# A change to a kernel

A Trainium2 kernel in raw Bass. Each change is traced through the code before it is run; then its result is given, and at the end why.

## The inputs

From the reference program:

~~~python
D_MODEL = 1024
BATCH = 1
SEQ = 512
DEPTH = 1
GRID_W = 64
HEAD_DIM = 64
ATTN_WIDTH = D_MODEL // 2
N_ATTN_HEADS = ATTN_WIDTH // HEAD_DIM
N_KV_HEADS = N_ATTN_HEADS // 4
KV_WIDTH = N_KV_HEADS * HEAD_DIM
SSM_WIDTH = D_MODEL // 2
SSM_HEAD_DIM = 64
SSM_HEADS = SSM_WIDTH // SSM_HEAD_DIM
SSM_GROUPS = 2
SSM_STATE = 128
SSM_CHUNK = 128
CONV_K = 5
XBC_WIDTH = SSM_WIDTH + 2 * SSM_GROUPS * SSM_STATE
D_MIX = ATTN_WIDTH + SSM_WIDTH
IN_SPLITS = (ATTN_WIDTH,
             ATTN_WIDTH + KV_WIDTH,
             ATTN_WIDTH + 2 * KV_WIDTH,
             ATTN_WIDTH + 2 * KV_WIDTH + SSM_WIDTH,
             ATTN_WIDTH + 2 * KV_WIDTH + SSM_WIDTH + XBC_WIDTH)
IN_WIDTH = IN_SPLITS[-1] + 2 * SSM_HEADS
Q_BLOCK = 128
ROPE_THETA = 10000.0
ROPE_AXIS_DIM = HEAD_DIM // 2
N_EXPERTS = 32
TOP_K = 4
D_EXPERT = D_MODEL
SWIGLU_LIMIT = 7.0
SWIGLU_ALPHA = 1.702
MOE_BLOCK = 128
EPS = 1e-6
kernel_name = "hymba_ssd_axial_gqa_moe_encoder"
_drawn_inputs = setup_inputs
def setup_inputs(seed: int = 0) -> dict:
    key = jax.random.key(seed)
    ks = jax.random.split(key, 24)
    f32 = jnp.float32
    nrm = lambda k, shape, s: jax.random.normal(k, shape, f32) * s
    gain = lambda k, shape: 1.0 + 0.02 * jax.random.normal(k, shape, f32)
    dt0 = jnp.exp(jax.random.uniform(ks[7], (DEPTH, 2, SSM_HEADS), f32) * (math.log(0.1) - math.log(0.001)) + math.log(0.001))
    return {
        "x": nrm(ks[0], (BATCH, SEQ, D_MODEL), 1.0),
        "norm_mix": gain(ks[1], (DEPTH, D_MODEL)),
        "w_in": nrm(ks[2], (DEPTH, D_MODEL, IN_WIDTH), D_MODEL ** -0.5),
        "q_norm": gain(ks[3], (DEPTH, HEAD_DIM)),
        "k_norm": gain(ks[4], (DEPTH, HEAD_DIM)),
        "conv_w": nrm(ks[5], (DEPTH, CONV_K, XBC_WIDTH), CONV_K ** -0.5),
        "conv_b": nrm(ks[6], (DEPTH, XBC_WIDTH), 0.02),
        "dt_bias": dt0 + jnp.log(-jnp.expm1(-dt0)),
        "a_log": jnp.log(jax.random.uniform(ks[8], (DEPTH, 2, SSM_HEADS), f32, 1.0, 16.0)),
        "d_skip": gain(ks[9], (DEPTH, SSM_HEADS)),
        "ssm_norm": gain(ks[10], (DEPTH, SSM_WIDTH)),
        "attn_norm": gain(ks[11], (DEPTH, ATTN_WIDTH)),
        "w_out": nrm(ks[12], (DEPTH, D_MIX, D_MODEL), D_MIX ** -0.5),
        "norm_ffn": gain(ks[13], (DEPTH, D_MODEL)),
        "w_router": nrm(ks[14], (DEPTH, D_MODEL, N_EXPERTS), D_MODEL ** -0.5),
        "b_router": nrm(ks[15], (DEPTH, N_EXPERTS), 0.01),
        "w_gate": nrm(ks[16], (DEPTH, N_EXPERTS, D_MODEL, D_EXPERT), D_MODEL ** -0.5),
        "b_gate": nrm(ks[17], (DEPTH, N_EXPERTS, D_EXPERT), 0.01),
        "w_up": nrm(ks[18], (DEPTH, N_EXPERTS, D_MODEL, D_EXPERT), D_MODEL ** -0.5),
        "b_up": nrm(ks[19], (DEPTH, N_EXPERTS, D_EXPERT), 0.01),
        "w_down": nrm(ks[20], (DEPTH, N_EXPERTS, D_EXPERT, D_MODEL), D_EXPERT ** -0.5),
        "b_down": nrm(ks[21], (DEPTH, N_EXPERTS, D_MODEL), 0.01),
    }
def setup_inputs(seed=0):
    import zlib
    import numpy as np
    out = dict(_drawn_inputs(seed))
    spreads = {}
    factors = {'d_skip': 13.317, 'b_router': 2.782, 'b_gate': 8.0, 'b_up': 24.381, 'b_down': 8.0}
    for name, (base, spread) in spreads.items():
        noise = np.random.default_rng([zlib.crc32(name.encode()), seed]).standard_normal(out[name].shape)
        drawn = base * np.exp(spread * noise) if base else spread * noise
        out[name] = __import__('jax').numpy.asarray(drawn.astype(out[name].dtype))
    for name, factor in factors.items():
        out[name] = (out[name] * factor).astype(out[name].dtype)
    return out
~~~

## The kernel

This version passes the check below. Parts that the changes do not touch are left out, as marked.

~~~python
import concourse.bass as bass
from concourse import mybir
from collections import namedtuple
from contextlib import ExitStack
import numpy as np
F32 = mybir.dt.float32
F32R = mybir.dt.float32r
I32 = mybir.dt.int32
U32 = mybir.dt.uint32
ALU = mybir.AluOpType
ACT = mybir.ActivationFunctionType
AX = mybir.AxisListType
P = 128
SEQ, DM = 512, 1024
NT = SEQ // P
KT = DM // P
HD = 64
NH, NKV = 8, 2
SH, SG, SN = 8, 2, 128
HPG = SH // SG
AW = NH * HD
KVW = NKV * HD
SW = SH * HD
GW = SW // SG
# ... lines 25 to 29 left out
INW = DT0 + 2 * SH
CT = XBC // P
NE, TOPK = 32, 4
# ... lines 33 to 40 left out
SLOT = 4096
# ... lines 42 to 49 left out
FIXED = 2
# ... lines 51 to 71 left out
VISITS, AT = visits()
NV = len(VISITS)
# ... lines 74 to 106 left out
    return out + [(2, NE - 1, r) for r in range(PIECES)]
TURNING = turning_uses()
# ... lines 109 to 115 stand in the diff
C_GM = C_REP + P
C_EPS = C_GM + MAX_GROUPS
C_ROW = C_EPS + 1
# ... lines 119 to 124 left out
C_TOK = C_KROW + NE
C_FOLD = C_TOK + NT
# ... lines 127 to 129 left out
def constants():
# ... lines 131 to 155 left out
    first = np.maximum(FIXED - row, 0) * f(1 << 15) - row
# ... lines 157 to 161 left out
def units():
# ... lines 163 to 170 left out
    for c in range(NT):
        u += decay_units(c + 1) + [f"yd{c}"] + [f"sf{c}"] * (c < NT - 1) + [f"sb{c}"] * (c > 0)
    for s in range(STEPS):
        if s < NPAIR:
# ... lines 175 to 185 stand in the diff
def decay_units(c):
# ... lines 187 to 196 stand in the diff
    with ctx:
        def sem(name):
            return ctx.enter_context(nc.semaphore(name))
        big = ctx.enter_context(nc.sbuf_tensor("ring", [P, 8 * SLOT], F32))
        ring, rows = big[:, 0:6 * SLOT], big[:, 6 * SLOT:8 * SLOT]
# ... lines 202 to 204 left out
        def take(n):
            at[0] += n
            assert at[0] <= REST, at[0]
            return rest[:, at[0] - n:at[0]]
        def cut(ap, *sizes):
            names = "abcd"[:len(sizes)]
            return ap.rearrange(f"p ({' '.join(names)}) -> p {' '.join(names)}", **dict(zip(names, sizes)))
        const = take(C_END)
        c_le, c_ge, c_gt, c_lt, ident, ones, iota = (const[:, n * P:(n + 1) * P] for n in range(7))
        cos_t = cut(const[:, C_COS:C_SIN], NT, HD)
        sin_t = cut(const[:, C_SIN:C_END], NT, HD)
        eps_c, row_c, tok_c = const[:, C_EPS:C_EPS + 1], const[:, C_ROW:C_ROW + 1], const[:, C_TOK:C_FOLD]
        one_c = ones[:, 0:1]
# ... lines 218 to 222 left out
        dtb, alog, dsk = take(2 * SH), take(2 * SH), take(SH)
# ... lines 224 to 227 left out
        pc_att, pc_ssm, pc_ffn = pcol[:, 56:60], pcol[:, 60:64], pcol[:, 64:72]
        hTm = cut(rows[:, 0:SLOT], KT, SEQ)
# ... lines 230 to 236 left out
        probsT = [cut(xsb_w[:, 2048 + n * 512:2560 + n * 512], NT, P) for n in range(4)]
        xc_w = take(CT * SEQ)
        xc = cut(xc_w, CT, SEQ)
        zs_w = take(NT * SW)
        zs = cut(zs_w, NT, SW)
        vs_w = take(NT * KVW)
        vs = cut(vs_w, NT, KVW)
# ... lines 244 to 250 left out
        xs = cut(xs_w, NT, SW)
# ... lines 252 to 256 left out
        ytmp = [xpad_w[:, n * 512:n * 512 + 512] for n in range(2)]
        QKW = (NH + NKV) * HD
        qk_w = take(3 * QKW + 2 * KVW)
# ... lines 260 to 273 stand in the diff
        nmx = take(NT); ws = cut(take(NT * TOPK), NT, TOPK); wsum = take(NT); wrec = take(NT)
        items_f = cut(take(2 * IW), 2, IW)
        expert_i, over_i = take(NE), take(IW)
# ... lines 277 to 302 left out
        w_in = cut(ring[:, 0:KT * INW], KT, INW)
        x1 = cut(ring[:, SLOT:2 * SLOT], NT, DM)
        prev_w = ring[:, 2 * SLOT:2 * SLOT + 3072]
# ... lines 306 to 320 stand in the diff
        bank = [pair[n // 2][:, n % 2 * 512:n % 2 * 512 + 512] for n in range(8)]
        RINGB = 7
        order = units()
        where = {u: divmod(n, RINGB) for n, u in enumerate(order)}
# ... lines 325 to 327 left out
        def wait_full(eng, u):
            turn, b = where[u]
            eng.wait_ge(psum_full[b], turn + 1)
            return bank[b]
        def freed(ins, u):
            ins.then_inc(psum_free[where[u][1]], 1)
        def wait_taken(eng, u):
            turn, b = where[u]
            eng.wait_ge(psum_free[b], turn + 1)
# ... lines 337 to 343 stand in the diff
        s_conv, s_sgx, s_xc = sem("conv_ready"), sem("conv_sigmoid"), sem("xc_ready")
        s_dta, s_dtl, s_da = sem("dt_abs"), sem("dt_log"), sem("da_ready")
        s_sm, s_g = sem("scaled_mask"), sem("decay_ready")
        s_xdt, s_prev = sem("xdt_ready"), sem("prev_ready")
        s_qss, s_qrs, s_rot = sem("qk_copied"), sem("qk_rstd"), sem("qk_rotated")
        s_qsq = sem("qk_squares")
        s_zsig = sem("z_sigmoid")
# ... lines 351 to 358 stand in the diff
        s_wrg = sem("router_gained")
        s_key, s_prm, s_ovf = sem("keys_compared"), sem("order_columns"), sem("overflow_columns")
# ... lines 361 to 371 left out
        s_sgin, s_sg, s_act_, s_y, s_scat = (sem("gate_clamped"), sem("gate_sigmoid"), sem("act_ready"),
                                             sem("y_ready"), sem("scattered"))
        s_dvo, s_done, s_moves = sem("overflow_chain"), sem("overflow_done"), sem("pool_moves")
        w_in_d = d["w_in"][0].rearrange("(k p) n -> p k n", p=P)
        w_out_d = d["w_out"][0].rearrange("(k p) n -> p k n", p=P)
        x_d = d["x"][0].rearrange("(t p) n -> t p n", p=P)
        out_d = out[0]
        hn_d = hn
# ... lines 380 to 382 left out
        def over(ap, k):
            return ap.unsqueeze(2).to_broadcast([P, ap.shape[1], k])
# ... lines 385 to 389 left out
        BIASES = ("b_gate", "b_up", "b_down")
# ... lines 391 to 395 left out
        scattered = [sum(VISITS[w][1] for w in range(v)) for v in range(NV + 1)]
# ... lines 397 to 476 left out
        def _(sp):
            def load(n, e):
                m, j, r = STREAM[n]
                turn, slot = at_piece[m, j, r]
                if turn:
                    piece_used(sp, n - NRING)
                sp.dma_start(pieces[slot], piece_source(m, e, r)).then_inc(s_raw[slot], 16)
            sp.dma_start(const, d["const"]).then_inc(s_const, 16)
            for t in range(NT):
                sp.dma_start(xsb[:, t, :], x_d[t]).then_inc(s_x[t], 16)
            for name, r0, n in (("norm_mix", 0, 8), ("conv_b", 8, 8), ("conv_w", 16, 40),
                                ("attn_norm", 56, 4), ("ssm_norm", 60, 4), ("norm_ffn", 64, 8)):
                src = d[name][0]
                if name == "conv_w":
                    src = src.rearrange("k (c p) -> (k c) p", p=P)
                else:
                    src = src.rearrange("(c p) -> c p", p=P)
# ... lines 494 to 499 stand in the diff
                                     (dsk, d["d_skip"][0]), (brow, d["b_router"][0]),
# ... lines 501 to 537 stand in the diff
                m, j, r = STREAM[n]
                if j not in held:
                    if j == FIXED:
                        sp.wait_ge(s_tab, 1)
                    held[j] = position_expert(sp, j)
                load(n, held[j])
            sp.wait_ge(s_over, 1)
            def over_loads(q):
                sp.wait_ge(s_done, q + 1)
                e = over_expert(sp, q)
                for m in range(3):
                    src = d[BIASES[m]][0, e]
                    for k in range(NQ):
                        sp.dma_start(bias_x[k * TOK:(k + 1) * TOK, m * QW:(m + 1) * QW],
                                     bc(src[k * QW:(k + 1) * QW], TOK)).then_inc(s_bover, 16)
# ... lines 553 to 558 left out
        def _(pool):
# ... lines 560 to 562 left out
            for c in range(NT):
                for di, mask in enumerate((c_gt, c_lt)):
                    for g in range(SG):
# ... lines 566 to 570 left out
                        nc.gpsimd.tensor_tensor(
                            out=sm[k % 2], in0=times(mask, HPG),
                            in1=over(da[:, c, di * SH + g * HPG:di * SH + (g + 1) * HPG], P),
# ... lines 574 to 583 stand in the diff
            p = nc.gpsimd
            p.tensor_copy(payload[:, :, :, 0], over(tok_c, NE)).then_inc(s_pay, 1)
            pool.wait_ge(s_hst, 16 * NT)
            def gather(vi):
# ... lines 588 to 590 left out
                if not isinstance(vi.n, int):
                    pool.sem_inc(s_moves, 1)
# ... lines 593 to 617 left out
            pool.wait_ge(s_ost, 16 * NT)
            for j in range(NE + 1):
                if j + 2 < NE:
                    for vi in visit_at[j + 2]:
                        gather(vi)
# ... lines 623 to 638 stand in the diff
            def link(ins):
                chain[0] += 1
                ins.then_inc(s_act, 1)
                act.wait_ge(s_act, chain[0])
            def rms(out, ss, n):
                link(nc.scalar.activation(out, ss, ACT.Ln, scale=1.0 / n, bias=eps_c))
                return nc.scalar.activation(out, out, ACT.Exp, scale=-0.5)
# ... lines 646 to 651 left out
            rms(rstd, ssq, DM).then_inc(s_rstd, 1)
# ... lines 653 to 671 left out
            def copy_out(u, dst, n=512):
                ps = wait_full(act, u)
                src = ps[:, 0:n]
                if len(dst.shape) == 3:
                    src = cut(src, dst.shape[1], dst.shape[2])
                freed(nc.scalar.activation(dst, src, ACT.Copy), u)
# ... lines 678 to 723 left out
            copy_out("z1", zs[:, 1, :])
            copy_out("z2", zs[:, 2, :])
            copy_out("z3", zs[:, 3, :])
# ... lines 727 to 741 stand in the diff
                        wait_full(act, f"p{s - 2}b")
                    for h in range(2):
                        ps = wait_full(act, f"s{s}{'ab'[h]}")
                        head = s % 4 * 2 + h
                        freed(nc.scalar.activation(probs[s % 2 * 2 + h], ps[:, :], ACT.Exp, scale=HD ** -0.5,
                                                   bias=nb[s % 2][:, h:h + 1],
                                                   accum_out=sums[:, s // 4 % 2, head:head + 1]), f"s{s}{'ab'[h]}")
                if 1 <= s <= NPAIR:
                    n = s - 1
                    if n >= 2:
# ... lines 752 to 772 stand in the diff
                    if t:
                        wait_full(act, f"lg{t - 1}")
                        act.wait_ge(s_hst, 16 * t)
# ... lines 776 to 781 left out
                    rms(nrs[:, 2, t:t + 1], nss[:, 2, t:t + 1], DM).then_inc(s_x1n, 1)
            act.wait_ge(s_h, NT)
            act.dma_start(hn_d[(NT - 1) * P:NT * P, :], hrw).then_inc(s_hst, 16)
# ... lines 785 to 809 left out
            def weigh(vi):
                wait_unit_taken(act, vi.units[2])
                for g in range(vi.G):
                    y = yrow_b[vi.b][:, g * QW:(g + 1) * QW]
                    ins = nc.scalar.activation(y, y, ACT.Copy, scale=wv[vi.ring][:, g:g + 1])
                ins.then_inc(s_y, 1)
# ... lines 816 to 839 left out
        def _(dve):
            v = nc.vector
            chain = [0]
            def link(ins):
                chain[0] += 1
                ins.then_inc(s_dve, 1)
                dve.wait_ge(s_dve, chain[0])
            def tt(out, a, b, op=ALU.mult):
                return v.tensor_tensor(out=out, in0=a, in1=b, op=op)
# ... lines 849 to 883 left out
            for n, ch in enumerate(CHANNELS):
# ... lines 885 to 888 left out
                for j in range(1, CONV):
                    ins = v.scalar_tensor_tensor(out=acc, in0=xpad[:, n % 2, j:j + SEQ],
# ... lines 891 to 919 left out
            def by_head(ap):
                return cut(ap, SH, HD)
# ... lines 922 to 969 left out
            for c in range(NT):
# ... lines 971 to 997 stand in the diff
                v.tensor_reduce(out=msk[:, t, :], in_=chosen[:, t, :, :].rearrange("p k e -> p e k"), axis=AX.X,
                                op=ALU.add).then_inc(s_cnt, 1)
            def weigh(t):
                dve.wait_ge(s_rte, t + 1)
                link(v.reciprocal(wrec[:, t:t + 1], wsum[:, t:t + 1]))
                link(v.tensor_scalar(out=ws[:, t, :], in0=ws[:, t, :], scalar1=wrec[:, t:t + 1], scalar2=None,
                                     op0=ALU.mult))
                link(tt(weighed[:, t, :, :], chosen[:, t, :, :], over(ws[:, t, :], NE)))
                link(v.tensor_reduce(out=payload[:, t, :, 1], in_=weighed[:, t, :, :].rearrange("p k e -> p e k"),
                                     axis=AX.X, op=ALU.add))
# ... lines 1008 to 1010 left out
            def onehot_tiles(vi, e, tiles):
                c = vi.G * TOK
                buf = cut((onehot_x if vi.off else onehot)[:, 0:NT * c], NT, c)
                for t in tiles:
                    v.tensor_scalar(out=buf[:, t, :], in0=iota[:, 0:c], scalar1=vi.off + 1.0,
                                    scalar2=posm[:, t, bass.ds(e, 1)], op0=ALU.add, op1=ALU.is_equal)
            for s in range(STEPS):
                if s < NPAIR:
                    if s >= 2:
                        wait_taken(dve, f"s{s - 2}b")
                    for h in range(2):
                        ps = wait_full(dve, f"s{s}{'ab'[h]}")
                        ins = v.reduce_max(nb[s % 2][:, h:h + 1], ps[:, :], AX.X)
                    link(ins)
                    v.tensor_scalar(out=nb[s % 2], in0=nb[s % 2], scalar1=-HD ** -0.5, scalar2=None,
                                    op0=ALU.mult).then_inc(s_nb, 1)
                if 1 <= s <= NPAIR:
                    n = s - 1
                    if n >= 2:
# ... lines 1030 to 1080 stand in the diff
                    if t == 0:
# ... lines 1082 to 1089 stand in the diff
                    wait_taken(dve, f"lg{t}")
                    link(v.max(m8[:, t, :], lg[:, t, :]))
                    v.tensor_scalar(out=nmx[:, t:t + 1], in0=m8[:, t, 0:1], scalar1=-1.0, scalar2=None,
                                    op0=ALU.mult).then_inc(s_rt, 1)
# ... lines 1094 to 1272 left out
        def _(pe):
            T = nc.tensor
            def begin(u):
                turn, b = where[u]
                if turn:
                    pe.wait_ge(psum_free[b], turn)
                return bank[b]
            def end(ins, u):
                ins.then_inc(psum_full[where[u][1]], 1)
            def transposes(u, ins_):
                ps = begin(u)
                for n, a in enumerate(ins_):
                    k = a.shape[0]
                    last = T.transpose(ps[:, n * P:n * P + k], a, ident[0:k, 0:k])
                end(last, u)
# ... lines 1288 to 1316 left out
            def project(u, t, a, b, src=None, w=None):
                src, w = (hTm, w_in) if src is None else (src, w)
                ps = begin(u)
                for k in range(KT):
                    last = T.matmul(ps[:, 0:b - a], src[:, k, t * P:(t + 1) * P], w[:, k, a:b],
                                    start=(k == 0), stop=(k == KT - 1))
                end(last, u)
# ... lines 1324 to 1394 left out
            def attend(p):
                i, j = divmod(p, 4)
                if i and j == 0:
# ... lines 1398 to 1410 stand in the diff
                for t in range(NT - 1):
                    for k in range(t + 1):
                        last = T.matmul(ps[:, t * NE:(t + 1) * NE], ones if k < t else c_lt, msk[:, k, :],
                                        start=(k == 0), stop=(k == t))
                end(last, "cue")
            for t in range(NT):
                wait_taken(pe, f"tk{t}")
            for s in range(STEPS):
                if s < NPAIR:
                    i, j = divmod(s, 4)
                    pss = [begin(f"s{s}{h}") for h in "ab"]
                    for h in range(2):
                        r = slice(h * HD, (h + 1) * HD)
                        end(T.matmul(pss[h][:, :], qT[r, j, i * P:(i + 1) * P], kT[r, 2 * j // (NH // NKV), :],
                                     start=True, stop=True), f"s{s}{'ab'[h]}")
                if 1 <= s <= NPAIR:
                    for h in range(2):
# ... lines 1428 to 1437 stand in the diff
                            ps = begin(f"{name}{c}")
                            for g in range(SG):
# ... lines 1440 to 1473 stand in the diff
                    for k in range(KT):
                        if k == KT // 2:
                            wait_taken(pe, f"th{t}b")
# ... lines 1477 to 1629 left out
def kernel(**inputs):
# ... lines 1631 to 1640 left out
    hn = nc.dram_tensor("normed_rows", (SEQ, DM), F32, kind="Internal").ap()
# ... lines 1642 to 1644 left out
~~~

## The check

Each version is built for the chip and then run in the instruction-level simulator with its race detector on. The run must end, and the outputs must be finite and agree with the reference within bounds. A version can fail by a data race, a semaphore race, a deadlock, NaN or inf, wrong values, a read of memory that it has not written, or a refusal by the build. The simulator fills memory that was never written with NaN and refuses most reads of bytes that still belong to an earlier tile.

## Change 1, to the kernel above

~~~diff
--- before.py
+++ after.py
@@ -109,7 +109,7 @@
 UNITS = product_units()
 STREAM = weight_stream()
 SETS = 3
-RING_AT = (0, 1, 16, 4, 5, 14, 15, 6, 7, 8, 9, 12, 13, 2, 3, 10, 11)
+RING_AT = (0, 1, 12, 13, 16, 4, 5, 6, 7, 8, 2, 14, 15, 10, 11, 3, 9)
 OVER_USES = [("d", 0), ("r", 0), ("x", 0), ("x", 1), ("a", 0), ("a", 1)]
 C_LE, C_GE, C_GT, C_LT, C_ID, C_ONE, C_IOTA = (n * P for n in range(7))
 C_REP = 7 * P
@@ -175,11 +175,18 @@
             u += [f"s{s}a", f"s{s}b"]
         if 1 <= s <= NPAIR:
             u += [f"p{s - 1}a", f"p{s - 1}b"]
-        if s % 4 == 3 and s < NPAIR:
-            u += [f"yf{s // 4}"] * (s // 4 > 0) + [f"yb{s // 4}"] * (s // 4 < NT - 1)
-        for first, names in ((TM, ("tm{}a", "tm{}b")), (OP, ("op{}a", "op{}b", "th{}a")), (TH, ("th{}b",)), (LG, ("lg{}",))):
-            if turn_at(s, first) is not None:
-                t = turn_at(s, first)
+        if turn_at(s, RS, 4) is not None:
+            u += [f"rs{turn_at(s, RS, 4)}"]
+        if turn_at(s, TS, 2) is not None:
+            u += [f"ts{turn_at(s, TS, 2)}"]
+        if turn_at(s, YO, 2) is not None:
+            i = turn_at(s, YO, 2)
+            u += [f"yf{i}"] * (i > 0) + [f"yb{i}"] * (i < NT - 1)
+        if turn_at(s, OS, 2) is not None:
+            u += [f"os{turn_at(s, OS, 2)}{h}" for h in "ab"]
+        for first, names in ((OP, ("an{}", "op{}a", "op{}b", "th{}a")), (TH, ("th{}b",)), (LG, ("lg{}",))):
+            if turn_at(s, first, 4) is not None:
+                t = turn_at(s, first, 4)
                 for name in names:
                     u += ["cue"] * (name == "op{}b" and t == NT - 1) + [name.format(t)]
     return u + ["cum", "cnt", "cnc", "rnk", "prm"]
@@ -187,10 +194,11 @@
     return [f"cb{c}"] + [f"sg{c}{d}{g}" for d in "fb" for g in range(SG)] if c < NT else []
 CHANNELS = (6, 7, 4, 5, 0, 1, 2, 3)
 NPAIR = NT * NH // 2
-TM, OP, TH, LG = 7, 8, 9, 10
+YO, TS, OS = 1, 3, 5
+RS, OP, TH, LG = 5, 6, 7, 8
 STEPS = LG + 4 * (NT - 1) + 1
-def turn_at(s, first):
-    t, r = divmod(s - first, 4)
+def turn_at(s, first, every):
+    t, r = divmod(s - first, every)
     return t if r == 0 and 0 <= t < NT else None
 def hybrid_layer(nc, d, out, hn):
     ctx = ExitStack()
@@ -260,14 +268,19 @@
         qk, qk2, qk3 = (qk_w[:, n * QKW:(n + 1) * QKW] for n in range(3))
         dtT = qk2[:, 0:SEQ]
         kd = cut(qk_w[:, 3 * QKW:], NKV, 2, HD)
-        mixa, mixs, junk = (qk_w[:, n * 512:n * 512 + 512] for n in range(3))
+        mixs = [qk_w[:, n * 512:n * 512 + 512] for n in range(2)]
+        junk = qk_w[:, 1024:1536]
+        wr = cut(qk_w[:, 3 * QKW:], KT, NE)
+        mixaT = [cut(xc_w[:, n * 512:n * 512 + 512], NH // 2, P) for n in range(2)]
+        rsT, sqT = (xc_w[:, n * 512:n * 512 + 512] for n in (2, 3))
+        mixsT = [cut(xc_w[:, n * 512:n * 512 + 512], SH // 2, P) for n in (4, 5)]
         ssq = take(NT); rstd = take(NT)
         dt_w = take(4 * NT * 16)
         dtr, dta, dtv, da = (cut(dt_w[:, n * NT * 16:(n + 1) * NT * 16], NT, 16) for n in range(4))
         ex = cut(take(NT * 48), NT, 48)
         qss = take(10); qrs = take(10)
         nb = [take(2) for _ in range(2)]
-        sums = cut(take(2 * NH), 2, NH); rsum = take(NH)
+        sums = cut(take(2 * NH), 2, NH)
         nss = cut(take(3 * 8), 3, 8); nrs = cut(take(3 * 8), 3, 8)
         lg = cut(take(NT * NE), NT, NE)
         m8 = cut(take(NT * 8), NT, 8); ix8 = cut(take(NT * 8), NT, 8); ixf = cut(take(NT * 8), NT, 8)
@@ -306,15 +319,15 @@
         prevf = {c: prev_w[:, (c - 1) * 512:c * 512] for c in (1, 2, 3)}
         prevb = {c: prev_w[:, 1536 + c * 512:2048 + c * 512] for c in (0, 1, 2)}
         ydsb = cut(ring[:, 2 * SLOT + 3072:2 * SLOT + 5120], NT, SW)
-        w_out = cut(ring[:, 13312:21504], KT, DM)
-        ta = ring[:, 21504:23552]
-        xn = cut(ta, 2, DM)
+        w_out_s = cut(ring[:, 7 * 2048:9 * 2048], KT // 2, DM)
+        ta = ring[:, 9 * 2048:10 * 2048]
+        w_out_a = cut(ring[:, 10 * 2048:12 * 2048], KT // 2, DM)
+        xn = cut(xc_w[:, 0:2 * DM], 2, DM)
         xd = [[w[:, n * 512:n * 512 + 512] for n in range(4)] for w in (ta, rows[:, 0:2048])]
         hrw = ta[:, 0:DM]
         hrT = cut(ta[:, DM:2 * DM], KT, P)
-        sgx = [ring[:, 23552 + n * 512:24064 + n * 512] for n in range(2)]
-        cbm = cut(ring[:, 23552:24064], 2, SG * P)
-        wr = cut(ring[:, 24064:24064 + KT * NE], KT, NE)
+        sgx = [ring[:, KT * INW + n * 512:KT * INW + n * 512 + 512] for n in range(2)]
+        cbm = cut(ytmp[0], 2, SG * P)
         praw = hTm[:, 0, 0:P]
         junkx = qT.rearrange("p a b -> p (a b)")[:, 0:DM]
         pair = [ctx.enter_context(nc.psum_tensor(f"pair{n}", [P, 1024], F32)) for n in range(4)]
@@ -337,7 +350,7 @@
         s_const, s_par, s_rows = sem("const_in"), sem("par_in"), sem("rows_in")
         s_x = [sem(f"x{t}_in") for t in range(NT)]
         s_win = [sem(f"w_in{n}_in") for n in range(3)]
-        s_wout, s_wr, s_gffn = sem("w_out_in"), sem("w_router_in"), sem("gain_ffn_in")
+        s_woa, s_wos, s_wr, s_gffn = sem("w_out_attn_in"), sem("w_out_ssd_in"), sem("w_router_in"), sem("gain_ffn_in")
         s_xr = [sem(f"x{t}_again") for t in range(NT)]
         s_rstd, s_xn, s_pad0 = sem("rstd_ready"), sem("xn_ready"), sem("pads_zeroed")
         s_act, s_dve = sem("act_chain"), sem("dve_chain")
@@ -351,8 +364,9 @@
         s_nb = sem("row_max")
         s_of, s_ofree = sem("attn_full"), sem("attn_taken")
         s_ys, s_yn = sem("ssd_rows"), sem("ssd_rstd")
-        s_an = sem("attn_rstd")
-        s_mixa, s_mixs = sem("mix_attn"), sem("mix_ssd")
+        s_an, s_sq = sem("attn_rstd"), sem("attn_squares")
+        s_rs, s_mixs = sem("sums_inverted"), sem("mix_ssd")
+        s_skip, s_y0, s_zg, s_wog = sem("skip_scaled"), sem("skip_added"), sem("z_gated"), sem("w_out_gained")
         s_x1n, s_h = sem("x1_rstd"), sem("h_ready")
         s_hst, s_ost = sem("h_stored"), sem("x1_stored")
         s_rt, s_rte, s_cnt = sem("logit_max"), sem("weights_exp"), sem("mask_ready")
@@ -494,6 +508,8 @@
                 sp.dma_start(praw[r0:r0 + n, :], src).then_inc(s_par, 16)
             for n, (a, b) in enumerate(((XBC0, INW), (0, Z0), (Z0, XBC0))):
                 sp.dma_start(w_in[:, :, a:b], w_in_d[:, :, a:b]).then_inc(s_win[n], 16)
+                if n == 2:
+                    sp.dma_start(w_out_a, w_out_d[:, 0:KT // 2, :]).then_inc(s_woa, 16)
                 if n == 0:
                     for dst, src in ((dtb, d["dt_bias"][0].rearrange("a h -> (a h)")),
                                      (alog, d["a_log"][0].rearrange("a h -> (a h)")),
@@ -501,37 +517,53 @@
                                      (qk[:, 0:HD], d["q_norm"][0]), (qk[:, HD:2 * HD], d["k_norm"][0])):
                         sp.dma_start(dst, bc(src)).then_inc(s_rows, 16)
             wait_full(sp, f"z{NT - 1}")
+            sp.dma_start(w_out_s, w_out_d[:, KT // 2:KT, :]).then_inc(s_wos, 16)
             for t in range(NT):
                 sp.dma_start(x1[:, t, :], x_d[t]).then_inc(s_xr[t], 16)
-            sp.dma_start(w_out, w_out_d).then_inc(s_wout, 16)
+            wait_full(sp, f"tk{NT - 1}")
             sp.dma_start(wr, d["w_router"][0].rearrange("(k p) n -> p k n", p=P)).then_inc(s_wr, 16)
             load(0, 0)
             load(1, 0)
+            wait_full(sp, f"yd{NT - 1}")
             wait_full(sp, f"sb{NT - 1}")
             sp.dma_start(gffn, bc(d["norm_ffn"][0])).then_inc(s_gffn, 16)
-            for t in range(NT):
-                if t == NT - 1:
-                    sp.wait_ge(s_ys, NT)
-                    wait_full(sp, f"yf{NT - 1}")
-                    for n in (2, 3, 4):
-                        load(n, 0)
-                    wait_full(sp, f"p{NPAIR - 1}b")
-                    load(5, 0)
-                    sp.wait_ge(s_of, NPAIR)
-                    load(6, 0)
+            load(2, 0)
+            load(3, 0)
+            def store(t):
                 wait_taken(sp, f"op{t}a")
                 wait_taken(sp, f"op{t}b")
                 sp.dma_start(out_d[t * P:(t + 1) * P, :], x1[:, t, :]).then_inc(s_ost, 16)
-                if t == NT - 1:
-                    for n in range(7, 13):
-                        load(n, STREAM[n][1])
-                if t < NT - 1:
-                    sp.wait_ge(s_h, t + 1)
-                    sp.dma_start(hn_d[t * P:(t + 1) * P, :], hrw).then_inc(s_hst, 16)
+            def store_normed(t):
+                sp.wait_ge(s_h, t + 1)
+                sp.dma_start(hn_d[t * P:(t + 1) * P, :], hrw).then_inc(s_hst, 16)
+            store(0)
+            store_normed(0)
+            sp.wait_ge(s_y0, NT)
+            load(4, 0)
+            sp.wait_ge(s_ys, NT)
+            wait_full(sp, f"yf{NT - 1}")
+            for n in (5, 6, 7):
+                load(n, 0)
+            store(1)
+            store_normed(1)
+            wait_full(sp, f"os{NT - 1}b")
+            for n in (8, 9):
+                load(n, STREAM[n][1])
+            sp.wait_ge(s_ost, 16 * 2)
+            load(10, STREAM[10][1])
+            store(2)
+            store_normed(2)
+            wait_full(sp, f"p{NPAIR - 1}b")
+            load(11, STREAM[11][1])
+            sp.wait_ge(s_of, NPAIR)
+            load(12, STREAM[12][1])
+            store(NT - 1)
+            for n in (13, 14):
+                load(n, STREAM[n][1])
             sp.wait_ge(s_ost, 16 * NT)
             sp.wait_ge(s_hst, 16 * NT)
             wait_full(sp, f"lg{NT - 1}")
-            for n in (13, 14, 15, 16):
+            for n in (15, 16):
                 load(n, STREAM[n][1])
             held = {}
             for n in range(NRING, len(STREAM)):
@@ -574,10 +606,24 @@
                             op=ALU.mult).then_inc(s_sm, 1)
                         k += 1
             wait_taken(pool, "par")
+            pool.wait_ge(s_woa, 16)
+            for n in range(KT // 2):
+                nc.gpsimd.tensor_tensor(out=w_out_a[:, n, :], in0=w_out_a[:, n, :],
+                                        in1=pc_att[:, n:n + 1].to_broadcast([P, DM]), op=ALU.mult).then_inc(s_wog, 1)
+            pool.wait_ge(s_xdt, NT)
+            for c in range(NT):
+                nc.gpsimd.tensor_tensor(out=cut(xs[:, c, :], SH, HD), in0=cut(xs[:, c, :], SH, HD), in1=over(dsk, HD),
+                                        op=ALU.mult).then_inc(s_skip, 1)
+            for c in range(NT):
+                wait_taken(pool, f"yd{c}")
+                pool.wait_ge(s_skip, c + 1)
+                nc.gpsimd.tensor_tensor(out=ydsb[:, c, :], in0=ydsb[:, c, :], in1=xs[:, c, :], op=ALU.add).then_inc(s_y0, 1)
+                pool.wait_ge(s_zsig, c + 1)
+                nc.gpsimd.tensor_tensor(out=zs[:, c, :], in0=zs[:, c, :], in1=xc[:, c, :], op=ALU.mult).then_inc(s_zg, 1)
             pool.wait_ge(s_wr, 16)
             nc.gpsimd.tensor_tensor(out=wr, in0=wr, in1=over(pc_ffn, NE), op=ALU.mult).then_inc(s_wrg, 1)
             wait_full(pool, f"yf{NT - 1}")
-            pool.wait_ge(s_ys, NT)
+            wait_full(pool, f"os{NT - 1}b")
             nc.gpsimd.memset(xc_w[:, 2 * DM:4 * DM], 0.0).then_inc(s_zero, 1)
             pool.wait_ge(s_zero, 1)
             pool.wait_ge(s_of, NPAIR)
@@ -623,16 +669,16 @@
                 if j:
                     for vi in visit_at[j - 1]:
                         scatter(vi)
-            pool.wait_ge(s_scat, 16 * scattered[NV])
-            pool.sem_inc(s_done, 1)
             pool.wait_ge(s_over, 1)
             def over_rows(q):
                 vi = over_visit(q)
+                pool.wait_ge(s_scat, vi.scattered * 16)
+                pool.sem_inc(s_done, 1)
                 gather(vi)
                 scatter(vi)
                 pool.wait_ge(s_scat, (vi.scattered + MAX_GROUPS) * 16)
-                pool.sem_inc(s_done, 1)
             overflow(pool, over_rows)
+            pool.wait_ge(s_scat, 16 * scattered[NV])
         @block.scalar
         def _(act):
             chain = [0]
@@ -727,15 +773,22 @@
             take_heads(3)
             for c in range(NT):
                 decays(c + 1)
+                if c == NT - 1:
+                    for n in range(NT):
+                        nc.scalar.activation(xc[:, n, :], zs[:, n, :], ACT.Sigmoid).then_inc(s_zsig, 1)
                 copy_out(f"yd{c}", ydsb[:, c, :])
-            for c in range(NT):
-                nc.scalar.activation(xc[:, c, :], zs[:, c, :], ACT.Sigmoid).then_inc(s_zsig, 1)
             def weights(t):
                 act.wait_ge(s_rt, t + 1)
                 nc.scalar.activation(ws[:, t, :], m8[:, t, 0:TOPK], ACT.Exp, bias=nmx[:, t:t + 1],
                                      accum_out=wsum[:, t:t + 1]).then_inc(s_rte, 1)
             nc.scalar.preload_act_table_set(LN_AND_EXP)
             for s in range(STEPS):
+                if turn_at(s, OP, 4) is not None:
+                    i = turn_at(s, OP, 4)
+                    act.wait_ge(s_ofree, i + 1)
+                    if i:
+                        wait_full(act, f"an{i - 1}")
+                    nc.scalar.activation(sqT, mixaT[i % 2].rearrange("p a b -> p (a b)"), ACT.Square).then_inc(s_sq, 1)
                 if s < NPAIR:
                     act.wait_ge(s_nb, s + 1)
                     if s >= 2:
@@ -752,21 +805,25 @@
                         act.wait_ge(s_of, n - 1)
                     ps = wait_full(act, f"p{n}a")
                     freed(nc.scalar.activation(probsT[n % 2 * 2], cut(ps[:, :], NT, P), ACT.Copy), f"p{n}a")
-                if turn_at(s, 5) is not None:
-                    i = turn_at(s, 5)
-                    act.wait_ge(s_ofree, i + 1)
-                    link(nc.scalar.activation(junk, mixa, ACT.Square, accum_out=nss[:, 0, i:i + 1]))
-                    rms(nrs[:, 0, i:i + 1], nss[:, 0, i:i + 1], AW).then_inc(s_an, 1)
-                if turn_at(s, 3) is not None:
-                    i = turn_at(s, 3)
+                if turn_at(s, RS, 4) is not None:
+                    i = turn_at(s, RS, 4)
+                    if i:
+                        act.wait_ge(s_ofree, i)
+                    copy_out(f"rs{i}", rsT)
+                if turn_at(s, YO + 1, 2) is not None:
+                    i = turn_at(s, YO + 1, 2)
                     act.wait_ge(s_ys, i + 1)
                     for g in range(SG):
                         col = i * SG + g
-                        link(nc.scalar.activation(junk[:, 0:GW], mixs[:, g * GW:(g + 1) * GW], ACT.Square,
+                        link(nc.scalar.activation(junk[:, 0:GW], mixs[i % 2][:, g * GW:(g + 1) * GW], ACT.Square,
                                                   accum_out=nss[:, 1, col:col + 1]))
                     rms(nrs[:, 1, i * SG:(i + 1) * SG], nss[:, 1, i * SG:(i + 1) * SG], GW).then_inc(s_yn, 1)
-                if turn_at(s, OP) is not None:
-                    t = turn_at(s, OP)
+                if turn_at(s, OP, 4) is not None:
+                    t = turn_at(s, OP, 4)
+                    ps = wait_full(act, f"an{t}")
+                    freed(nc.scalar.activation(nrs[:, 0, t:t + 1], ps[:, 0:1], ACT.Ln, scale=1.0 / AW, bias=eps_c), f"an{t}")
+                    wait_taken(act, f"an{t}")
+                    nc.scalar.activation(nrs[:, 0, t:t + 1], nrs[:, 0, t:t + 1], ACT.Exp, scale=-0.5).then_inc(s_an, 1)
                     if t == NT - 1:
                         for c in range(t):
                             weights(c)
@@ -971,27 +1028,28 @@
                 if c < NT - 1:
                     chunk(c + 1)
                 states(c)
-            link(tt(by_head(ytmp[0]), by_head(prevb[2]), over(ex[:, 2, 40:48], HD)))
-            link(tt(prevb[1], prevb[1], ytmp[0], ALU.add))
-            link(tt(by_head(ytmp[0]), by_head(prevb[1]), over(ex[:, 1, 40:48], HD)))
-            tt(prevb[0], prevb[0], ytmp[0], ALU.add).then_inc(s_prev, 1)
-            dve.wait_ge(s_prev, 1)
+            def carry_back():
+                link(tt(by_head(ytmp[0]), by_head(prevb[2]), over(ex[:, 2, 40:48], HD)))
+                link(tt(prevb[1], prevb[1], ytmp[0], ALU.add))
+                link(tt(by_head(ytmp[0]), by_head(prevb[1]), over(ex[:, 1, 40:48], HD)))
+                tt(prevb[0], prevb[0], ytmp[0], ALU.add).then_inc(s_prev, 1)
+                dve.wait_ge(s_prev, 1)
             def combine(i):
-                dve.wait_ge(s_zsig, i + 1)
-                link(tt(zs[:, i, :], zs[:, i, :], xc[:, i, :]))
-                link(tt(by_head(ytmp[0]), by_head(xs[:, i, :]), over(dsk, HD)))
-                link(tt(ytmp[0], ytmp[0], ydsb[:, i, :], ALU.add))
+                dve.wait_ge(s_y0, i + 1)
+                total = ydsb[:, i, :]
                 for name, col, has in (("yf", 0, i > 0), ("yb", 8, i < NT - 1)):
                     if has:
                         ps = wait_full(dve, f"{name}{i}")
                         freed(tt(by_head(ytmp[1]), by_head(ps[:, :]), over(ex[:, i, col:col + 8], HD)), f"{name}{i}")
                         wait_taken(dve, f"{name}{i}")
-                        link(tt(ytmp[0], ytmp[0], ytmp[1], ALU.add))
-                if i:
-                    wait_full(dve, f"tm{i - 1}b")
+                        link(tt(ytmp[0], total, ytmp[1], ALU.add))
+                        total = ytmp[0]
+                dve.wait_ge(s_zg, i + 1)
+                if i >= 2:
+                    wait_full(dve, f"ts{i - 2}")
                 else:
                     wait_full(dve, f"tk{NT - 1}")
-                tt(mixs, ytmp[0], zs[:, i, :]).then_inc(s_ys, 1)
+                tt(mixs[i % 2], ytmp[0], zs[:, i, :]).then_inc(s_ys, 1)
             def choose(t):
                 link(v.tensor_copy(ixf[:, t, :], ix8[:, t, :].bitcast(U32)))
                 link(tt(chosen[:, t, :, :], times(iota[:, 0:NE], TOPK), over(ixf[:, t, 0:TOPK], NE), ALU.is_equal))
@@ -1030,51 +1088,64 @@
                         dve.wait_ge(s_of, n - 1)
                     ps = wait_full(dve, f"p{n}b")
                     freed(v.tensor_copy(probsT[n % 2 * 2 + 1], cut(ps[:, :], NT, P)), f"p{n}b")
-                if turn_at(s, 6) is not None:
-                    i = turn_at(s, 6)
-                    dve.wait_ge(s_an, i + 1)
-                    v.tensor_scalar(out=mixa, in0=mixa, scalar1=nrs[:, 0, i:i + 1], scalar2=None,
-                                    op0=ALU.mult).then_inc(s_mixa, 1)
-                if turn_at(s, 5) is not None:
-                    i = turn_at(s, 5)
+                if s == 0:
+                    carry_back()
+                if turn_at(s, RS - 1, 4) is not None:
+                    i = turn_at(s, RS - 1, 4)
                     wait_taken(dve, f"s{4 * i + 3}b")
-                    link(v.reciprocal(rsum, sums[:, i % 2, :]))
+                    if i:
+                        wait_full(dve, f"an{i - 1}")
+                    else:
+                        dve.wait_ge(s_zg, NT)
+                    v.reciprocal(by_head(sqT), over(sums[:, i % 2, :], HD)).then_inc(s_rs, 1)
+                if s == NPAIR:
+                    for c in range(NT - 1):
+                        choose(c)
+                if turn_at(s, RS, 4) is not None:
+                    i = turn_at(s, RS, 4)
+                    wait_taken(dve, f"rs{i}")
                     dve.wait_ge(s_of, 4 * i + 4)
-                    if i:
-                        wait_full(dve, f"tm{i - 1}b")
-                    tt(cut(mixa, NH, HD), cut(bank[7][:, :], NH, HD), over(rsum, HD)).then_inc(s_ofree, 1)
-                if turn_at(s, 3) is not None:
-                    combine(turn_at(s, 3))
-                if turn_at(s, 4) is not None:
-                    i = turn_at(s, 4)
+                    if i >= 2:
+                        wait_full(dve, f"op{i - 2}b")
+                    tt(mixaT[i % 2], cut(bank[7][:, :], NH // 2, P), cut(rsT, NH // 2, P)).then_inc(s_ofree, 1)
+                if turn_at(s, TS, 2) is not None:
+                    i = turn_at(s, TS, 2)
                     dve.wait_ge(s_yn, i + 1)
-                    tt(cut(mixs, SG, GW), cut(mixs, SG, GW), over(nrs[:, 1, i * SG:(i + 1) * SG], GW)
+                    tt(cut(mixs[i % 2], SG, GW), cut(mixs[i % 2], SG, GW), over(nrs[:, 1, i * SG:(i + 1) * SG], GW)
                        ).then_inc(s_mixs, 1)
-                if turn_at(s, TM) is not None:
-                    t = turn_at(s, TM)
-                    for h, gain in enumerate((pc_att, pc_ssm)):
-                        u = f"tm{t}{'ab'[h]}"
+                if turn_at(s, YO, 2) is not None:
+                    combine(turn_at(s, YO, 2))
+                if turn_at(s, TS + 1, 2) is not None:
+                    i = turn_at(s, TS + 1, 2)
+                    ps = wait_full(dve, f"ts{i}")
+                    if i >= 2:
+                        wait_full(dve, f"os{i - 2}b")
+                    freed(tt(mixsT[i % 2], cut(ps[:, :], 4, P), over(pc_ssm, P)), f"ts{i}")
+                if turn_at(s, OS, 2) is not None:
+                    t = turn_at(s, OS, 2)
+                    dve.wait_ge(s_xr[t], 16)
+                    for h in range(2):
+                        u = f"os{t}{'ab'[h]}"
                         ps = wait_full(dve, u)
-                        freed(tt(hTm[:, 4 * h:4 * h + 4, t * P:(t + 1) * P], cut(ps[:, :], 4, P), over(gain, P)), u)
-                if turn_at(s, OP) is not None:
-                    t = turn_at(s, OP)
+                        part = x1[:, t, h * 512:h * 512 + 512]
+                        freed(tt(part, ps[:, :], part, ALU.add), u)
+                if turn_at(s, OP, 4) is not None:
+                    t = turn_at(s, OP, 4)
                     if t == NT - 1:
-                        for c in range(t):
-                            choose(c)
-                        for c in range(t):
-                            weigh(c)
                         ps = wait_full(dve, "cue")
                         freed(place(posm[:, 0:t, :], ps[:, 0:t * NE], msk[:, 0:t, :]), "cue")
                         wait_taken(dve, "cue")
                         onehot_tiles(visit_at[0][0], 0, range(t))
-                    dve.wait_ge(s_xr[t], 16)
+                    dve.wait_ge(s_an, t + 1)
                     for h in range(2):
+                        wait_taken(dve, f"os{t}{'ab'[h]}")
                         u = f"op{t}{'ab'[h]}"
                         ps = wait_full(dve, u)
                         part = x1[:, t, h * 512:h * 512 + 512]
-                        freed(tt(part, ps[:, :], part, ALU.add), u)
-                if turn_at(s, TH) is not None:
-                    t = turn_at(s, TH)
+                        freed(v.scalar_tensor_tensor(out=part, in0=ps[:, :], scalar=nrs[:, 0, t:t + 1], in1=part,
+                                                     op0=ALU.mult, op1=ALU.add), u)
+                if turn_at(s, TH, 4) is not None:
+                    t = turn_at(s, TH, 4)
                     ps = wait_full(dve, f"th{t}b")
                     freed(v.tensor_copy(hrT[:, 4:8, :], cut(ps[:, :], 4, P)), f"th{t}b")
                     dve.wait_ge(s_x1n, t + 1)
@@ -1082,8 +1153,11 @@
                         dve.wait_ge(s_gffn, 16)
                     v.scalar_tensor_tensor(out=hrw, in0=x1[:, t, :], scalar=nrs[:, 2, t:t + 1], in1=gffn,
                                            op0=ALU.mult, op1=ALU.mult).then_inc(s_h, 1)
-                if turn_at(s, LG) is not None:
-                    t = turn_at(s, LG)
+                if turn_at(s, LG, 4) is not None:
+                    t = turn_at(s, LG, 4)
+                    if t == NT - 1:
+                        for c in range(t):
+                            weigh(c)
                     ps = wait_full(dve, f"lg{t}")
                     freed(v.scalar_tensor_tensor(out=lg[:, t, :], in0=ps[:, 0:NE], scalar=nrs[:, 2, t:t + 1], in1=brow,
                                                  op0=ALU.mult, op1=ALU.add), f"lg{t}")
@@ -1398,13 +1472,26 @@
                     pe.wait_ge(s_ofree, i)
                 for h in range(2):
                     wait_taken(pe, f"p{p}{'ab'[h]}")
-                for h in range(2):
-                    head = 2 * j + h
-                    kv = head // (NH // NKV)
-                    for kt in range(NT):
-                        last = T.matmul(bank[7][:, head * HD:(head + 1) * HD], probsT[p % 2 * 2 + h][:, kt, :],
-                                        vs[:, kt, kv * HD:(kv + 1) * HD], start=(kt == 0), stop=(kt == NT - 1))
+                kv = 2 * j // (NH // NKV)
+                for kt in range(NT):
+                    for h in range(2):
+                        last = T.matmul(bank[7][h * HD:(h + 1) * HD, j * P:(j + 1) * P], vs[:, kt, kv * HD:(kv + 1) * HD],
+                                        probsT[p % 2 * 2 + h][:, kt, :], start=(kt == 0), stop=(kt == NT - 1))
                 last.then_inc(s_of, 1)
+            def out_half(u, src, w, h, between=None):
+                ps = begin(u)
+                for k in range(KT // 2):
+                    if between and k in between:
+                        between[k]()
+                    last = T.matmul(ps[:, :], src[:, k, :], w[:, k, h * 512:h * 512 + 512],
+                                    start=(k == 0), stop=(k == KT // 2 - 1))
+                end(last, u)
+            def attn_squares(t):
+                pe.wait_ge(s_sq, t + 1)
+                ps = bank[where[f"an{t}"][1]]
+                for n in range(NH // 2):
+                    last = T.matmul(ps[:, 0:1], sqT[:, n * P:(n + 1) * P], one_c, start=(n == 0), stop=(n == NH // 2 - 1))
+                end(last, f"an{t}")
             def before_last_tile():
                 pe.wait_ge(s_cnt, NT - 1)
                 ps = begin("cue")
@@ -1428,10 +1515,21 @@
                         wait_taken(pe, f"s{s - 1}{'ab'[h]}")
                         transposes(f"p{s - 1}{'ab'[h]}",
                                    [probs[(s - 1) % 2 * 2 + h][:, n * P:(n + 1) * P] for n in range(NT)])
+                if turn_at(s, RS, 4) is not None:
+                    i = turn_at(s, RS, 4)
+                    pe.wait_ge(s_rs, i + 1)
+                    ps = begin(f"rs{i}")
+                    for n in range(NH // 2):
+                        last = T.transpose(ps[:, n * P:(n + 1) * P], sqT[:, n * P:(n + 1) * P], ident)
+                    end(last, f"rs{i}")
                 if 2 <= s <= NPAIR + 1:
                     attend(s - 2)
-                if turn_at(s, 3) is not None:
-                    c = turn_at(s, 3)
+                if turn_at(s, TS, 2) is not None:
+                    i = turn_at(s, TS, 2)
+                    pe.wait_ge(s_mixs, i + 1)
+                    transposes(f"ts{i}", [mixs[i % 2][:, n * P:(n + 1) * P] for n in range(4)])
+                if turn_at(s, YO, 2) is not None:
+                    c = turn_at(s, YO, 2)
                     pe.wait_ge(s_prev, 1)
                     for name, prev, has in (("yf", prevf, c > 0), ("yb", prevb, c < NT - 1)):
                         if has:
@@ -1440,34 +1538,30 @@
                                 last = T.matmul(ps[:, g * GW:(g + 1) * GW], xc[:, 6 + g, c * P:(c + 1) * P],
                                                 prev[c][:, g * GW:(g + 1) * GW], start=True, stop=True)
                             end(last, f"{name}{c}")
-                if turn_at(s, TM) is not None:
-                    t = turn_at(s, TM)
-                    pe.wait_ge(s_mixa, t + 1)
-                    transposes(f"tm{t}a", [mixa[:, n * P:(n + 1) * P] for n in range(4)])
-                    pe.wait_ge(s_mixs, t + 1)
-                    transposes(f"tm{t}b", [mixs[:, n * P:(n + 1) * P] for n in range(4)])
-                if turn_at(s, OP) is not None:
-                    t = turn_at(s, OP)
-                    wait_taken(pe, f"tm{t}a")
-                    wait_taken(pe, f"tm{t}b")
-                    pe.wait_ge(s_wout, 16)
-                    project(f"op{t}a", t, 0, 512, hTm, w_out)
+                if turn_at(s, OS, 2) is not None:
+                    t = turn_at(s, OS, 2)
+                    wait_taken(pe, f"ts{t}")
+                    pe.wait_ge(s_wos, 16)
+                    for h in range(2):
+                        out_half(f"os{t}{'ab'[h]}", mixsT[t % 2], w_out_s, h)
+                if turn_at(s, OP, 4) is not None:
+                    t = turn_at(s, OP, 4)
+                    pe.wait_ge(s_ofree, t + 1)
+                    pe.wait_ge(s_wog, KT // 2)
+                    begin(f"an{t}")
+                    out_half(f"op{t}a", mixaT[t % 2], w_out_a, 0, {2: lambda: attn_squares(t)})
                     if t == NT - 1:
                         before_last_tile()
-                    ps = begin(f"op{t}b")
-                    for k in range(KT):
-                        if k == KT - 2:
-                            wait_taken(pe, f"op{t}a")
-                            transposes(f"th{t}a", [x1[:, t, n * P:(n + 1) * P] for n in range(4)])
-                        last = T.matmul(ps[:, :], hTm[:, k, t * P:(t + 1) * P], w_out[:, k, 512:DM],
-                                        start=(k == 0), stop=(k == KT - 1))
-                    end(last, f"op{t}b")
-                if turn_at(s, TH) is not None:
-                    t = turn_at(s, TH)
+                    def first_rows():
+                        wait_taken(pe, f"op{t}a")
+                        transposes(f"th{t}a", [x1[:, t, n * P:(n + 1) * P] for n in range(4)])
+                    out_half(f"op{t}b", mixaT[t % 2], w_out_a, 1, {3: first_rows})
+                if turn_at(s, TH, 4) is not None:
+                    t = turn_at(s, TH, 4)
                     wait_taken(pe, f"op{t}b")
                     transposes(f"th{t}b", [x1[:, t, n * P:(n + 1) * P] for n in range(4, 8)])
-                if turn_at(s, LG) is not None:
-                    t = turn_at(s, LG)
+                if turn_at(s, LG, 4) is not None:
+                    t = turn_at(s, LG, 4)
                     wait_taken(pe, f"th{t}a")
                     pe.wait_ge(s_wrg, 1)
                     ps = begin(f"lg{t}")
~~~

### Trace

1. Hunks in the diff's order.
   - `RING_AT`: new order of weight slots.
   - `units()`: new PSUM order with `rs`, `ts`, `os`, `an` in place of `tm`.
   - `YO, TS, OS = 1, 3, 5`, `RS, OP, TH, LG = 5, 6, 7, 8`; `turn_at` gains a period.
   - Buffers: `mixs` doubled, `wr` in `qk_w`; `mixaT`, `rsT`, `sqT`, `mixsT`, `xn` in `xc_w`; `w_out_s`, `w_out_a`, `ta`, `sgx`, `cbm` moved.
   - Semaphores: `s_woa`, `s_wos`, `s_sq`, `s_rs`, `s_skip`, `s_y0`, `s_zg`, `s_wog` added.
   - SP: loads and stores reordered.
   - Pool: gains `w_out_a`, the skip term and z gating; `s_done` and `s_scat` waits move.
   - ACT: z sigmoids earlier, squares into `sqT`, `rs` copied, `an` turned into a rstd.
   - DVE: `carry_back`, `combine`, the reciprocal spread, `mixaT`, `mixsT`, two additions into `x1`.
   - PE: transposed attention product in bank 7, `out_half`, `attn_squares`, `rs` and `ts` transposes.

2. Ring space in floats. With `INW` = 2320, `w_in` ends at 18560 and `sgx` takes 18560 to 19584. `w_out_s` is 14336 to 18432, `ta` 18432 to 20480, `w_out_a` 20480 to 24576. `w_out_a` meets neither `w_in` nor `sgx`. `w_out_s` loads after `wait_full(sp, f"z{NT - 1}")`. The first write of `xd` in `ta` is among left-out lines.

3. Slot reuse. Loads 5, 6, 7 go to slots 4, 5, 6 (8192 to 14336), over `prev_w` and `ydsb`, after `s_ys` = 4 and `yf3`. Loads 8 and 9 take slots 7 and 8 after `os3b` is full, the last read of `w_out_s`. Load 10 takes slot 2, tiles 0 and 1 of `x1`, after `s_ost` 32 and `s_h` 2, with only two stores issued. Loads 13 and 14 follow `op3b` taken. These close. Slot 16's address is left out.

4. Does the transposed attention product match its divisor? Bank 7 holds feature `h*64+d` on the partition and `j*P+token` on the column. `rsT` is the transpose of the reciprocals spread by head, in the same layout. The groups for h = 0 and h = 1 are open together, on partitions 0-63 and 64-127. The Trainium skill's PSUM page says that `first_mm` clears per bank and written quadrant, so neither clears the other. The layout agrees.

5. `sqT` is `xc_w` 1536 to 2048, which is `xc[:, 3, :]`, holding the last z sigmoid. The first reciprocal waits `s_zg` = 4, so the Pool has read it. Later reciprocals wait `an{i-1}` full, and the Square at OP waits `s_ofree`. That reuse is ordered.

6. PSUM ring. `where[u]` is `divmod(n, 7)`, and `begin` waits `psum_free[b] >= turn`, so a unit cannot begin until the unit seven places before it in `units()` is freed. Each new unit needs its freeing instruction to precede anything dependent on the later one.

   Step 3, relative places: s3a 0, s3b 1, p2a 2, p2b 3, ts0 4, yf1 5, yb1 6. Step 4: s4a 7, s4b 8, p3a 9, p3b 10. Step 5 starts with s5a at 11, which reuses the bank of `ts0`. The DVE frees `ts0` under `turn_at(s, TS + 1, 2)` at s = 4. It is free in time.

7. Step 5, counted afresh: s5a 0, s5b 1, p4a 2, p4b 3. `turn_at(5, RS, 4)` = 0 gives rs0 at 4. `turn_at(5, TS, 2)` = 1 gives ts1 at 5. `turn_at(5, YO, 2)` = 2 gives yf2 6 and yb2 7. `turn_at(5, OS, 2)` = 0 gives os0a 8 and os0b 9. No OP, TH or LG unit falls here.

   Step 6 begins s6a 10, s6b 11, p5a 12, p5b 13. `p5a` is exactly seven places after `ts1`, whatever the start of the list is.

8. Is `ts1` freed before the PE needs that bank? Its only consumer is `freed(tt(mixsT[i % 2], cut(ps[:, :], 4, P), over(pc_ssm, P)), f"ts{i}")`, under `turn_at(s, TS + 1, 2)`. For i = 1 that is s = 4 + 2 = 6. At s = 5, (5 - 4) is odd, so nothing frees it.

   Inside step 6 the DVE runs in code order: row maxima of `s6a` and `s6b`, then `ps = wait_full(dve, f"p{n}b")` with n = 5, then, further down, the block that frees `ts1`.

   The PE in step 6 issues the score products, then `transposes(f"p{s - 1}{'ab'[h]}", ...)`, with `p5a` before `p5b`. `transposes` calls `begin("p5a")`, which waits for `ts1` to be freed.

9. The cycle is closed: the PE waits at `begin("p5a")` for the DVE's `mixsT` write of `ts1`; the DVE stands earlier in its queue at `wait_full(dve, "p5b")`; `p5b` is issued by the PE after `p5a`. Can another increment of that bank's `psum_free` satisfy the wait? The count must equal the number of earlier units on the bank, each freed once. With `ts1` unfreed it stays one short, and no later unit of the bank can begin. Nothing breaks the cycle.

10. Do the engines get as far as step 6? At s = 5 the DVE waits `rs0` taken (ACT, same step), `s_of` 4 (PE `attend(3)` at step 5) and `s_yn` 2 (ACT at s = 4). Then `combine(2)` waits `yf2`, and `os0a` and `os0b` wait only for `s5b` and `p4a`, freed by ACT. In step 6, `s6a` needs `p4b` and `s6b` needs `rs0`, both freed. The engines can reach step 6.

11. The pattern recurs at step 7: s7a 0, s7b 1, p6a 2, p6b 3, ts2 4, yf3 5, os1a 6, os1b 7, th0b 8. Step 8 gives s8a 9, s8b 10, p7a 11, seven after `ts2`, which the DVE would free only after its `p7b` copy. The same dependency appears there, though it would be met later.

12. Remaining places. `cbm` now shares `ytmp[0]`; whether `states` uses that buffer in between is in left-out lines. `wr` has 256 floats in the 256 of `kd`, loaded after `tk3` full. `over_rows` now waits `vi.scattered * 16` before `s_done`; its values are left out. None of these has a shown fault before step 6. The certain one is the PE and DVE cycle over the bank shared by `ts1` and `p5a`, independent of timing. The forecast is a hang.

Verdict before the run: it deadlocks (chance of passing: 4 in 100).

### Result

The version deadlocked.

~~~text
DeadlockException: Deadlock detected!
simulate(): machine quiescent with 24 timeline(s) still parked — deadlock:
  core 0 I-1793: parked on SemWait { wait: SyncWait { sync_type: semaphore, id: 100, ant_name: Some("psum_full0"), wait_mode: sem_ge_imm, wait_value: Some(19), wait_reg: None }, receive_overhead_ns: 8 }
  core 0 I-2673: parked on SemWait { wait: SyncWait { sync_type: semaphore, id: 103, ant_name: Some("psum_full3"), wait_mode: sem_ge_imm, wait_value: Some(17), wait_reg: None }, receive_overhead_ns: 8 }
  core 0 I-3876: parked on SemWait { wait: SyncWait { sync_type: semaphore, id: 104, ant_name: Some("psum_full4"), wait_mode: sem_ge_imm, wait_value: Some(17), wait_reg: None }, receive_overhead_ns: 7 }
[cut]
~~~

## Trying a fix

Steps 8 and 9 hold: `psum_full3` 17 and `psum_full4` 17 fit `p5a` and `p5b`; `psum_full0` 19 fits `yf3`. The PE's line is cut. `ts` must be freed before the `p` copy. Another ordering slip: `choose(2)` at step 16 precedes `lg2`; step 17 cures it.

~~~diff
--- before.py
+++ after.py
@@ -1083,4 +1083,10 @@
                     v.tensor_scalar(out=nb[s % 2], in0=nb[s % 2], scalar1=-HD ** -0.5, scalar2=None,
                                     op0=ALU.mult).then_inc(s_nb, 1)
+                if turn_at(s, TS + 1, 2) is not None:
+                    i = turn_at(s, TS + 1, 2)
+                    ps = wait_full(dve, f"ts{i}")
+                    if i >= 2:
+                        wait_full(dve, f"os{i - 2}b")
+                    freed(tt(mixsT[i % 2], cut(ps[:, :], 4, P), over(pc_ssm, P)), f"ts{i}")
                 if 1 <= s <= NPAIR:
                     n = s - 1
@@ -1099,5 +1105,5 @@
                         dve.wait_ge(s_zg, NT)
                     v.reciprocal(by_head(sqT), over(sums[:, i % 2, :], HD)).then_inc(s_rs, 1)
-                if s == NPAIR:
+                if s == NPAIR + 1:
                     for c in range(NT - 1):
                         choose(c)
@@ -1116,10 +1122,4 @@
                 if turn_at(s, YO, 2) is not None:
                     combine(turn_at(s, YO, 2))
-                if turn_at(s, TS + 1, 2) is not None:
-                    i = turn_at(s, TS + 1, 2)
-                    ps = wait_full(dve, f"ts{i}")
-                    if i >= 2:
-                        wait_full(dve, f"os{i - 2}b")
-                    freed(tt(mixsT[i % 2], cut(ps[:, :], 4, P), over(pc_ssm, P)), f"ts{i}")
                 if turn_at(s, OS, 2) is not None:
                     t = turn_at(s, OS, 2)
~~~

At steps 6 and 8 the DVE now frees `ts1` and `ts2` before waiting for `p5b` and `p7b`; their producers were issued a step earlier. Counting the seven-bank ring through `lg3` shows no further cycle. `choose(2)` now follows `lg2` and still precedes `cue` at step 18. The risk lies in what the hang hid: left-out users of `ytmp[0]`, the weight ring order, or the moved overflow waits. A pass is somewhat likelier than not. Chance of passing: 66 in 100.

The patched version passed the check.

The run confirms the patch: it cures the cycle, and neither of its two moves was run alone (nothing ran on a chip). The move of the `ts` block gives up only that the `p` copies and, at steps 4 and 8, the spread reciprocal could go ahead of the `mixsT` product. The head of the DVE's step, before the row maxima, would do too. That step 16 was too early for `choose(2)` rests on the write of `ix8`, likely in the left-out lines of the `lg` block.

## Why change 1 failed

The rule is the code's own: `begin` waits `psum_free[b] >= turn`, and each queue runs in order, so the freeing instruction must not stand behind a wait, direct or through another engine, for what the PE does at or after the unit that reuses the bank. Before the change no unit was left over to a later DVE step in this way: the DVE freed both `tm` units under `TM`, the step in which PE issued them.

The second fault, which no run showed by itself, breaks a plain order rule: a reader must follow its writer in the queue. Before the change `choose` ran under `OP` for the last tile, at step 8 + 12 = 20, after the tile-2 `lg` block at 10 + 8 = 18. The change moved `choose` to 16, ahead of that block in the same step.

A chip would hang on the cycle too (not run): these are the program's own semaphores and in-order queues, and the Trainium skill's page on hangs lists unsatisfiable waits as a cause.

The trace in hindsight. Steps 7 to 9 decided it, and they hold. Step 10 is false in "`os0a` and `os0b` wait only for `s5b` and `p4a`": PE first runs `wait_taken(pe, f"ts{t}")` and `pe.wait_ge(s_wos, 16)`. Both can be met, so the finding stands.

The trace missed the order of `choose(2)` and the tile-2 `lg` block, which the hang hid. It would have shown by setting the step of `if s == NPAIR` beside `LG + 4 * 2`. The patched version uses step 17.

The `cbm` reuse, slot 16's address and the `vi.scattered` values rested on left-out lines; the pass finds no fault there in the simulator.

To carry over. When units are added to a PSUM ring taken in a fixed order, check for each one that its freeing instruction stands, on its engine's queue, before any wait, direct or through another engine, for what the PE does at or after the unit that reuses its bank. When stages move by steps, compare each consumer's step and place with its producer's.
